# A change to a kernel

A Trainium2 kernel in Tile. Each change is traced through the code before it is run; then its result is given, and at the end why.

## The inputs

From the reference program:

~~~python
D_MODEL = 1024
BATCH = 1
SEQ = 1024
DEPTH = 1
N_MIXERS = 2
N_ATTN_LAYERS = (DEPTH + N_MIXERS - 1) // N_MIXERS
N_FOURIER_LAYERS = DEPTH // N_MIXERS
N_DIFF_HEADS = 8
DIFF_HEAD_DIM = D_MODEL // N_DIFF_HEADS // 2
DIFF_V_DIM = 2 * DIFF_HEAD_DIM
Q_BLOCK = 128
N_FOURIER_GROUPS = 4
FOURIER_GROUP_DIM = D_MODEL // N_FOURIER_GROUPS
N_EXPERT_GROUPS = 4
EXPERTS_PER_GROUP = 4
N_EXPERTS = N_EXPERT_GROUPS * EXPERTS_PER_GROUP
EXPERT_TOP_K = 2
D_EXPERT = D_MODEL // 2
N_ADA = 6
ADA_INIT_SCALE = 0.5
EPS = 1e-6
kernel_name = "hybrid_diffattn_fnet_hmoe_adaln"
_drawn_inputs = setup_inputs
def setup_inputs(seed: int = 0) -> dict:
    key = jax.random.key(seed)
    ks = jax.random.split(key, 24)
    D = D_MODEL
    def nrm(k, shape, scale):
        return jax.random.normal(k, shape, jnp.float32) * scale
    return {
        "x": nrm(ks[0], (BATCH, SEQ, D), 1.0),
        "c": nrm(ks[1], (BATCH, D), 1.0),
        "ada_w": nrm(ks[2], (DEPTH, D, N_ADA * D), ADA_INIT_SCALE * D ** -0.5),
        "ada_b": nrm(ks[3], (DEPTH, N_ADA * D), 0.02),
        "norm_mix": 1.0 + nrm(ks[4], (DEPTH, D), 0.02),
        "norm_ffn": 1.0 + nrm(ks[5], (DEPTH, D), 0.02),
        "attn_w_in": nrm(ks[6], (N_ATTN_LAYERS, D, 3 * D), D ** -0.5),
        "attn_lam_q1": nrm(ks[7], (N_ATTN_LAYERS, DIFF_HEAD_DIM), 0.1),
        "attn_lam_k1": nrm(ks[8], (N_ATTN_LAYERS, DIFF_HEAD_DIM), 0.1),
        "attn_lam_q2": nrm(ks[9], (N_ATTN_LAYERS, DIFF_HEAD_DIM), 0.1),
        "attn_lam_k2": nrm(ks[10], (N_ATTN_LAYERS, DIFF_HEAD_DIM), 0.1),
        "attn_subln": 1.0 + nrm(ks[11], (N_ATTN_LAYERS, DIFF_V_DIM), 0.02),
        "attn_w_out": nrm(ks[12], (N_ATTN_LAYERS, N_DIFF_HEADS * DIFF_V_DIM, D), (N_DIFF_HEADS * DIFF_V_DIM) ** -0.5),
        "fourier_w_in": nrm(ks[13], (N_FOURIER_LAYERS, D, D), D ** -0.5),
        "fourier_w_out": nrm(ks[14], (N_FOURIER_LAYERS, D, D), D ** -0.5),
        "router_group_w": nrm(ks[15], (DEPTH, D, N_EXPERT_GROUPS), D ** -0.5),
        "router_group_b": nrm(ks[16], (DEPTH, N_EXPERT_GROUPS), 0.01),
        "router_expert_w": nrm(ks[17], (DEPTH, D, N_EXPERT_GROUPS, EXPERTS_PER_GROUP), D ** -0.5),
        "router_expert_b": nrm(ks[18], (DEPTH, N_EXPERT_GROUPS, EXPERTS_PER_GROUP), 0.01),
        "expert_w_gate": nrm(ks[19], (DEPTH, N_EXPERTS, D, D_EXPERT), D ** -0.5),
        "expert_w_up": nrm(ks[20], (DEPTH, N_EXPERTS, D, D_EXPERT), D ** -0.5),
        "expert_w_down": nrm(ks[21], (DEPTH, N_EXPERTS, D_EXPERT, D), D_EXPERT ** -0.5),
        "norm_final": 1.0 + nrm(ks[22], (D,), 0.02),
    }
def setup_inputs(seed=0):
    import zlib
    import numpy as np
    out = dict(_drawn_inputs(seed))
    spreads = {}
    factors = {'norm_mix': 8.0,
     'norm_ffn': 5.288,
     'attn_lam_q1': 41.56,
     'attn_lam_k1': 60.744,
     'attn_lam_q2': 8.0,
     'attn_lam_k2': 8.0,
     'attn_subln': 7.882,
     'router_group_b': 8.0,
     'router_expert_b': 8.0,
     'norm_final': 8.038}
    for name, (base, spread) in spreads.items():
        noise = np.random.default_rng([zlib.crc32(name.encode()), seed]).standard_normal(out[name].shape)
        drawn = base * np.exp(spread * noise) if base else spread * noise
        out[name] = __import__('jax').numpy.asarray(drawn.astype(out[name].dtype))
    for name, factor in factors.items():
        out[name] = (out[name] * factor).astype(out[name].dtype)
    return out
~~~

## The kernel

This version passes the check below. Parts that the changes do not touch are left out, as marked.

~~~python
import concourse.bass as bass
import concourse.tile as tile
from concourse import mybir
F32 = mybir.dt.float32
F32R = mybir.dt.float32r
BF = mybir.dt.bfloat16
F16 = mybir.dt.float16
I32 = mybir.dt.int32
AF = mybir.ActivationFunctionType
OP = mybir.AluOpType
AX = mybir.AxisListType
PSUM = bass.MemoryType.PSUM
DRAM = bass.MemoryType.DRAM
P = 128
S = 1024
D = 1024
KT = D // P
TB = S // P
H = 8
DH = 64
G = 4
E = 4
NE = G * E
# ... lines 24 to 26 left out
PAD_ROWS = P
def f(ap):
    return ap.bitcast(F32)
def build(tc, x, c, ada_w, ada_b, norm_mix, norm_ffn, w_in, lq1, lk1, lq2, lk2, subln, w_out,
          rgw, rgb, rew, reb, wg, wu, wd, norm_final, out, dbg=None):
# ... lines 32 to 34 left out
    ada_w = ada_w[0]
    w_in = w_in[0].rearrange("(k p) n -> p k n", p=P)
    w_out = w_out[0].rearrange("(h p) n -> p h n", p=P)
    def bcast(row):
        return row.to_broadcast([P, row.shape[-1]])
    const = tc.alloc_tile_pool(name="const", bufs=1)
    dram = tc.alloc_tile_pool(name="dram", bufs=1, space=DRAM)
    od = dram.tile([H, P, S], F32, name="od")
    h2d = dram.tile([S + PAD_ROWS, D], F32, name="h2d")
    accd = dram.tile([S + PAD_ROWS, D], F32, name="accd")
    modd = dram.tile([4, D], F32, name="modd")
# ... lines 46 to 48 left out
    ident = const.tile([P, P], F32, name="ident")
    ones = const.tile([P, P], F32, name="ones")
    onesm = const.tile([P, P], F32, name="onesm")
    epst = const.tile([P, 1], F32, name="epst")
# ... lines 53 to 55 left out
    gcol = const.tile([P, 1], F32, name="gcol")
    nlam = const.tile([P, 1], F32, name="nlam")
    L = const.tile([P, TB, 20], F32, name="L")
    hpool = tc.alloc_tile_pool(name="hT", bufs=1)
    hH = hpool.tile([P, KT, S], F32R, name="hH", tag="hH")
    hL = hpool.tile([P, KT, S], F32R, name="hL", tag="hL")
    wpool = tc.alloc_tile_pool(name="w", bufs=2)
    WB = 2
    negd_pool = tc.alloc_tile_pool(name="negd", bufs=1)
    negd = negd_pool.tile([P, 1920], F16, name="negd")
    ps = tc.alloc_tile_pool(name="ps", bufs=1, space=PSUM)
    st = tc.alloc_tile_pool(name="start", bufs=1)
    def ps_s():
        return ps.tile([P, S], F32, name="S", bufs=2)
    def ps_mm():
        return ps.tile([P, 512], F32, name="mm", bufs=2)
    def ps_tp():
        return ps.tile([P, 4, P], F32, name="tp")
    def ps_av():
        return ps.tile([P, 512], F32, name="av")
    rows = st.tile([40, P], F32, name="rows")
    nc.sync.dma_start(rows[0:8], c.rearrange("b (k p) -> (b k) p", p=P))
# ... lines 78 to 83 stand in the diff
    xs = st.tile([P, TB, D], F32, name="xs")
    xv = x.rearrange("(t p) d -> p t d", p=P)
    for t in range(0, TB, 2):
        nc.sync.dma_start(xs[:, t:t + 2], xv[:, t:t + 2])
    NQ = 4
    QC = D // NQ
    KQ = KT // NQ
    adv = ada_w.rearrange("(k p) n -> p k n", p=P)
    aw = {}
    def load_aw(qt):
        for kh in range(2):
            a = st.tile([P, KT // 2, 2, QC], F32, name="aw", bufs=3)
            aw[qt, kh] = a
            for j in range(2):
                c0 = j * D + qt * QC
                nc.sync.dma_start(a[:, :, j], adv[:, kh * 4:kh * 4 + 4, c0:c0 + QC])
    load_aw(0)
    Q, K, V = {}, {}, {}
    WS = {}
    def load_split(h, m, lo=None, pool=None):
        raw = wpool.tile([P, KT, P], F32, name="wraw", bufs=2)
        n0 = m * D + h * P
        nc.sync.dma_start(raw, w_in[:, :, n0:n0 + P])
        nb = 1 if pool else 2
        wh = (pool or wpool).tile([P, KT, P], F32R, name="wh", bufs=nb)
        wl = (pool or wpool).tile([P, KT, P], F32R, name="wl", bufs=nb)
        nc.scalar.copy(wh, raw)
        (lo or nc.gpsimd).tensor_tensor(wl, raw, f(wh), op=OP.subtract)
        WS[h, m] = (wh, wl)
# ... lines 113 to 127 left out
    pc = ps_tp().rearrange("p a b -> p (a b)")
# ... lines 129 to 134 left out
    condc = const.tile([P, KT], F32, name="condc")
# ... lines 136 to 147 left out
    rst = st.tile([P, TB], F32, name="rst")
    for t in range(TB):
        junk = st.tile([P, D], F32, name="junk")
        nc.scalar.activation(junk, xs[:, t], AF.Square, accum_out=ss[:, t:t + 1])
        if t % 2 == 1:
            r = slice(t - 1, t + 1)
            nc.scalar.activation(rst[:, r], ss[:, r], AF.Ln, scale=1.0 / D, bias=epst)
            nc.scalar.activation(rst[:, r], rst[:, r], AF.Exp, scale=-0.5)
            for u in (t - 1, t):
                nc.gpsimd.tensor_scalar(xs[:, u], xs[:, u], rst[:, u:u + 1], None, op0=OP.mult)
    for th in range(4):
        for k in range(KT):
            if k % 2 == 0:
                pt = (ps_tp() if (k // 2) % 2 == 0 else ps_av().rearrange("p (a b) -> p a b", b=P))
            for t in range(2):
                nc.tensor.transpose(pt[:, (k % 2) * 2 + t], xs[:, th * 2 + t, k * P:(k + 1) * P], ident)
            if k % 2 == 1:
                dst = xT[:, k - 1:k + 1, th * 256:(th + 1) * 256].rearrange("p k (t q) -> p k t q", q=P)
                src = pt.rearrange("p (k t) q -> p k t q", k=2)
                if (k // 2) % 2 == 0:
                    nc.scalar.copy(dst, src)
                else:
# ... lines 170 to 176 stand in the diff
                nc.vector.tensor_scalar(macc, a, condc[:, 0:1], None, op0=OP.mult)
            else:
                nc.vector.scalar_tensor_tensor(macc, a, condc[:, k:k + 1], macc, op0=OP.mult, op1=OP.add)
        pm = ps_av()
        for j in range(2):
            for i in range(KQ):
                nc.tensor.matmul(pm[:, j * KQ + i:j * KQ + i + 1], macc[:, j, i * P:(i + 1) * P], ones[:, 0:1],
                                 start=True, stop=True)
        r = slice(qt * KQ, (qt + 1) * KQ)
        nc.vector.tensor_tensor(shcol[:, r], pm[:, 0:KQ], cols[:, 16 + qt * KQ:16 + (qt + 1) * KQ], op=OP.add)
        nc.vector.tensor_tensor(scol[:, r], pm[:, KQ:2 * KQ], cols[:, 24 + qt * KQ:24 + (qt + 1) * KQ], op=OP.add)
        nc.vector.scalar_tensor_tensor(scol[:, r], scol[:, r], 1.0, cols[:, 8 + qt * KQ:8 + (qt + 1) * KQ],
                                       op0=OP.add, op1=OP.mult)
        for k in range(qt * KQ, (qt + 1) * KQ):
            nc.scalar.activation(hH[:, k], xT[:, k], AF.Identity, scale=scol[:, k:k + 1], bias=shcol[:, k:k + 1])
            nc.gpsimd.tensor_scalar(xT[:, k], xT[:, k], scol[:, k:k + 1], shcol[:, k:k + 1], op0=OP.mult, op1=OP.add)
            nc.vector.tensor_tensor(hL[:, k], xT[:, k], f(hH[:, k]), op=OP.subtract)
    def chain_mm(pq, h, m, ch, k):
        wh, wl = WS[h, m]
        n = slice(ch * 512, (ch + 1) * 512)
        for i, (w, t) in enumerate(((wh, hH), (wh, hL), (wl, hH))):
            nc.tensor.matmul(pq, w[:, k], t[:, k, n], start=(k == 0 and i == 0), stop=(k == KT - 1 and i == 2))
            yield
    for qt in range(NQ):
# ... lines 201 to 210 stand in the diff
    at = tc.alloc_tile_pool(name="attn", bufs=1, reuse_waits="tile")
    def evac_q(h, ch, pq):
        sc = DH ** -0.5 * 2.0 ** (h + 1)
        a = at.tile([P, 2, 512], F32R, name="Q", bufs=3)
        nc.scalar.activation(a[0:64, 0], pq[0:64], AF.Copy, scale=sc)
        nc.scalar.activation(a[64:128, 1], pq[64:128], AF.Copy, scale=sc)
        nc.vector.scalar_tensor_tensor(a[64:128, 0], pq[0:64], sc, f(a[0:64, 0]), op0=OP.mult, op1=OP.subtract)
        nc.vector.scalar_tensor_tensor(a[0:64, 1], pq[64:128], sc, f(a[64:128, 1]), op0=OP.mult, op1=OP.subtract)
# ... lines 219 to 226 stand in the diff
        nc.vector.tensor_tensor(b[64:128, 2, n], pk[64:128], f(b[64:128, 0, n]), op=OP.subtract)
        nc.gpsimd.tensor_copy(b[64:128, 1, n], f(b[0:64, 0, n]))
        nc.gpsimd.tensor_copy(b[0:64, 2, n], f(b[64:128, 0, n]))
    def evac_v(h, ch, pv):
        vt = at.tile([P, 512], F32, name="vt")
        nc.scalar.copy(vt, pv)
        return vt
    def finish_v(h, ch, vt):
        pt = ps_mm()
        for i in range(4):
            nc.tensor.transpose(pt[:, i * P:(i + 1) * P], vt[:, i * P:(i + 1) * P], ident)
            yield
        v = at.tile([P, 2, 512], F32R, name="V", bufs=4)
        nc.scalar.copy(v[:, 0], pt)
# ... lines 241 to 264 stand in the diff
        for k in range(KT):
# ... lines 266 to 288 stand in the diff
        sps = [ps_s(), ps_s()]
        for m in range(2):
            for kc in range(2):
                n = slice(kc * 512, (kc + 1) * 512)
                nc.tensor.matmul(sps[m][:, n], a[:, m, q], b[:, 1 + m, n], start=True, stop=False)
        for kc in range(2):
            for m in range(2):
                n = slice(kc * 512, (kc + 1) * 512)
                r = slice(64 * m, 64 * m + 64)
                nc.tensor.matmul(sps[m][:, n], a[r, m, q], b[r, 0, n], start=False, stop=True)
        for m in range(2):
            e = at.tile([P, S], F32, name="E", bufs=4)
            mn = at.tile([P, 1], F32, name="mn", bufs=4)
            w0 = 896 - P * qb
            nc.vector.tensor_tensor_reduce(out=e, in0=sps[m], in1=negd[:, w0:w0 + S], op0=OP.add, op1=OP.min,
                                           scale=-slope, scalar=3.0e38, accum_out=mn)
            sm = at.tile([P, 1], F32, name="sm", bufs=4)
            nc.scalar.activation(e, e, AF.Exp, bias=mn, scale=-1.0, accum_out=sm)
            r = at.tile([P, 1], F32, name="r", bufs=4)
            nc.vector.reciprocal(r, sm)
            es.append(e)
            rs.append(r)
        r2 = at.tile([P, 1], F32, name="r2", bufs=4)
        nc.scalar.activation(es[0], es[0], AF.Copy, scale=rs[0])
        nc.vector.tensor_tensor(r2, rs[1], nlam, op=OP.mult)
        nc.vector.scalar_tensor_tensor(es[0], es[1], r2, es[0], op0=OP.mult, op1=OP.add)
        return es[0]
    AT = {}
    def tr(h, qb, a, kk):
        if qb % 2 == 0 and kk == 0:
            AT[h, qb // 2] = (at.tile([P, KT, 256], F32R, name="aH", bufs=2),
                              at.tile([P, KT, 256], F32R, name="aL", bufs=2))
        th, tl = AT[h, qb // 2]
        q = slice((qb % 2) * P, (qb % 2) * P + P)
        pt = ps_tp()
        for i in range(4):
            k = kk * 4 + i
            nc.tensor.transpose(pt[:, i], a[:, k * P:(k + 1) * P], ident)
        with tc.high_priority(offset=60):
# ... lines 328 to 333 stand in the diff
        for k in range(KT):
            v = V[h, k // 4]
            vk = slice((k % 4) * P, (k % 4) * P + P)
            nc.tensor.matmul(o, v[:, 0, vk], th[:, k], start=(k == 0), stop=False)
            nc.tensor.matmul(o, v[:, 0, vk], tl[:, k], start=False, stop=False)
            nc.tensor.matmul(o, v[:, 1, vk], th[:, k], start=False, stop=(k == KT - 1))
        sq = at.tile([P, 256], F32, name="sq", bufs=2)
        nc.scalar.activation(sq, o, AF.Square)
        return h, qp, po, sq
    def av_norm(h, qp, po, sq):
        o = po[:, 0:256]
        ms = po[:, 256:512]
        nc.tensor.matmul(ms, onesm, sq, start=True, stop=True)
        nc.scalar.activation(sq, ms, AF.Ln, bias=epst)
        nc.scalar.activation(sq, sq, AF.Exp, scale=-0.5)
# ... lines 349 to 524 stand in the diff
    njn = mp.tile([P, 1], F32, name="njn")
    nc.gpsimd.iota(njn, pattern=[[0, 1]], base=0, channel_multiplier=-1, allow_small_or_imprecise_dtypes=True)
    g2b = mp.tile([P, D], F32, name="g2b")
# ... lines 528 to 534 stand in the diff
        o = rtile(name, TB, 4)
        wm = rtile(name + "w", TB)
        v.tensor_tensor(o, src, mx[:, :, None].to_broadcast([P, TB, 4]), op=OP.is_equal)
        v.tensor_tensor(o, o, prib, op=OP.mult)
        v.tensor_reduce(wm, o, axis=AX.X, op=OP.max)
        v.tensor_tensor(o, o, wm[:, :, None].to_broadcast([P, TB, 4]), op=OP.is_equal)
        return o
    gl = L[:, :, 0:4]
    el = L[:, :, 4:20].rearrange("p t (g e) -> p t g e", g=G)
# ... lines 544 to 546 left out
    v.tensor_tensor(ge, gl, gmax[:, :, None].to_broadcast([P, TB, 4]), op=OP.subtract)
    nc.scalar.activation(ge, ge, AF.Exp)
    gw = rtile("gw", TB)
    v.tensor_reduce(gw, ge, axis=AX.X, op=OP.add)
# ... lines 551 to 553 left out
    v.tensor_tensor(t16, el, oGb, op=OP.mult)
    es = rtile("es", TB, E)
    v.tensor_reduce(es, t16.rearrange("p t g e -> p t e g"), axis=AX.X, op=OP.add)
# ... lines 557 to 583 left out
    ppos = mps.tile([P, TB, NE], F32, name="idx")
    nc.tensor.matmul(ppos, ut, mkb, start=True, stop=False)
    for t in range(TB - 1):
        nc.tensor.matmul(ppos[:, t + 1:], ob, mkb[:, t:t + 1].to_broadcast([P, TB - 1 - t, NE]),
                         start=False, stop=(t == TB - 2))
    pos1 = mp.tile([P, TB, NE], F32, name="pos1")
    v.scalar_tensor_tensor(pos1, ppos, 1.0, mk.rearrange("p t g e -> p t (g e)"), op0=OP.add, op1=OP.mult)
    pcnt = mps.tile([P, NE], F32, name="idx")
    for t in range(TB):
        nc.tensor.matmul(pcnt, ob, mkb[:, t], start=(t == 0), stop=(t == TB - 1))
    cnt = mp.tile([P, NE], I32, name="cnt")
    v.tensor_copy(cnt, pcnt)
    aux = mp.tile([P, TB, NE, 6], BF, name="aux")
    ti = rtile("ti", TB, NE)
    nc.gpsimd.iota(ti, pattern=[[0, TB], [0, NE]], base=0, channel_multiplier=1,
                   allow_small_or_imprecise_dtypes=True)
    v.tensor_copy(aux[:, :, :, 0], ti)
    ti2 = rtile("ti2", TB, NE)
    nc.gpsimd.iota(ti2, pattern=[[P, TB], [0, NE]], base=-S, channel_multiplier=0,
                   allow_small_or_imprecise_dtypes=True)
    v.tensor_copy(aux[:, :, :, 1], ti2)
    v.memset(aux[:, :, :, 2], 1.0)
    gr = gates.rearrange("p t g e -> p t (g e)")
    for i in range(3):
# ... lines 608 to 631 stand in the diff
        v.tensor_tensor(tt[:, :nb, 2], ax[:, :nb, 3], ax[:, :nb, 4], op=OP.add)
# ... lines 633 to 709 stand in the diff
    nfin = fp.tile([P, D], F32, name="nfin", bufs=1)
    nc.scalar.dma_start(nfin, bcast(norm_final.rearrange("(b n) -> b n", b=1)))
    for t in range(TB):
        xa = fp.tile([P, D], F32, name="xa")
        nc.sync.dma_start(xa, accd[t * P:(t + 1) * P])
        jk = fp.tile([P, D], F32, name="jk")
        s3 = fp.tile([P, 1], F32, name="s3")
        nc.scalar.activation(jk, xa, AF.Square, accum_out=s3)
        nc.scalar.activation(s3, s3, AF.Ln, scale=1.0 / D, bias=epst)
        nc.scalar.activation(s3, s3, AF.Exp, scale=-0.5)
        v.scalar_tensor_tensor(jk, xa, s3, nfin, op0=OP.mult, op1=OP.mult)
        nc.scalar.dma_start(out[t * P:(t + 1) * P], jk)
    pe_order.__exit__(None, None, None)
    fp.release()
    dram.release()
    const.release()
_INS = ["x", "c", "ada_w", "ada_b", "norm_mix", "norm_ffn", "attn_w_in", "attn_lam_q1", "attn_lam_k1",
        "attn_lam_q2", "attn_lam_k2", "attn_subln", "attn_w_out", "router_group_w", "router_group_b",
        "router_expert_w", "router_expert_b", "expert_w_gate", "expert_w_up", "expert_w_down", "norm_final"]
def kernel(**inputs):
# ... lines 730 to 734 left out
    for name in _INS:
        a = np.ascontiguousarray(inputs[name])
        arrays["in_" + name] = a
        args.append(nc.dram_tensor("in_" + name, a.shape, mybir.dt.from_np(a.dtype), kind="ExternalInput").ap())
# ... lines 739 to 743 left out
~~~

## The check

Each version is built for the chip and then run in the instruction-level simulator with its race detector on. The run must end, and the outputs must be finite and agree with the reference within bounds. A version can fail by a data race, a semaphore race, a deadlock, NaN or inf, wrong values, a read of memory that it has not written, or a refusal by the build. The simulator fills memory that was never written with NaN and refuses most reads of bytes that still belong to an earlier tile. Tile gives a tile its slot at its first write; tiles of one tag take their slots in the order in which the code first writes them, while other ready work may be reordered; a deadlock over slots is found when the kernel is built.

## Change 1, to the kernel above

~~~diff
--- before.py
+++ after.py
@@ -78,6 +78,11 @@
     nc.sync.dma_start(rows[8:16], norm_mix.rearrange("b (k p) -> (b k) p", p=P))
     nc.sync.dma_start(rows[16:32], ada_b[:, 0:2 * D].rearrange("b (k p) -> (b k) p", p=P))
     nc.sync.dma_start(rows[32:33], subln)
+    zr = st.tile([P, 256], F32, name="zr")
+    nc.gpsimd.memset(zr, 0.0)
+    for i in range(4):
+        nc.gpsimd.dma_start(h2d[S:S + PAD_ROWS, i * 256:(i + 1) * 256], zr)
+        nc.gpsimd.dma_start(accd[S:S + PAD_ROWS, i * 256:(i + 1) * 256], zr)
     lamv = st.tile([P, 4, DH], F32, name="lamv")
     for i, a in enumerate((lq1, lk1, lq2, lk2)):
         nc.scalar.dma_start(lamv[:, i], bcast(a))
@@ -170,7 +175,7 @@
                     nc.vector.tensor_copy(dst, src)
     chains = {}
     def mod_quarter(qt):
-        macc = st.tile([P, 2, QC], F32, name="macc", bufs=2)
+        macc = st.tile([P, 2, QC], F32, name="macc", bufs=1)
         for k in range(KT):
             a = aw[qt, k // 4][:, k % 4]
             if k == 0:
@@ -201,10 +206,10 @@
         mod_quarter(qt)
         if qt == 0:
             qp, vp = ps_s(), ps_s()
-            chains = {(1, 0): ps_mm(), (1, 1): ps_mm(), (0, 0): qp[:, 0:512], (0, 1): qp[:, 512:1024],
+            chains = {(1, 0): ps_mm(), (1, 1): ps_mm(), (0, 0): qp[:, 0:512],
                       (2, 0): vp[:, 0:512], (2, 1): vp[:, 512:1024]}
         for k in range(qt * KQ, (qt + 1) * KQ):
-            for (m, ch), pq in chains.items():
+            for (m, ch), pq in list(chains.items()):
                 for _ in chain_mm(pq, 0, m, ch, k):
                     pass
     st.release()
@@ -219,8 +224,8 @@
         Q[h, ch] = a
     def evac_k(h, ch, pk):
         if ch == 0:
-            K[h] = at.tile([P, 3, S], F32R, name="K", bufs=2)
-        b = K[h]
+            K[h, 0] = at.tile([P, 3, S], F32R, name="K", bufs=2)
+        b = K[h, ch] = K[h, 0]
         n = slice(ch * 512, (ch + 1) * 512)
         nc.scalar.copy(b[:, 0, n], pk)
         nc.vector.tensor_tensor(b[0:64, 1, n], pk[0:64], f(b[0:64, 0, n]), op=OP.subtract)
@@ -241,24 +246,19 @@
         nc.vector.tensor_tensor(v[:, 1], pt, f(v[:, 0]), op=OP.subtract)
         V[h, ch] = v
     def mm_gen(h, m, ch):
-        if ch == 0:
-            load_split(h, m)
         pq = ps_mm()
         for k in range(KT):
             yield from chain_mm(pq, h, m, ch, k)
         return pq
     def qkv_gen(h):
         load_split(h, 1)
+        load_split(h, 0)
         for ch in range(2):
-            pq = ps_mm()
-            for k in range(KT):
-                if ch == 0 and k == 4 and h > 1:
-                    yield from finish_v(h - 1, 1, VT[h - 1])
-                yield from chain_mm(pq, h, 1, ch, k)
+            pq = yield from mm_gen(h, 1, ch)
             evac_k(h, ch, pq)
-        for ch in range(2):
-            pq = yield from mm_gen(h, 0, ch)
-            evac_q(h, ch, pq)
+        pq = yield from mm_gen(h, 0, 0)
+        evac_q(h, 0, pq)
+        load_split(h, 2)
         pq = yield from mm_gen(h, 2, 0)
         vt = evac_v(h, 0, pq)
         pq = ps_mm()
@@ -266,23 +266,31 @@
             if k == 4:
                 yield from finish_v(h, 0, vt)
             yield from chain_mm(pq, h, 2, 1, k)
-        VT[h] = evac_v(h, 1, pq)
-    VT = {}
+        vt = evac_v(h, 1, pq)
+        pq = ps_mm()
+        for k in range(KT):
+            if k == 4:
+                yield from finish_v(h, 1, vt)
+            yield from chain_mm(pq, h, 0, 1, k)
+        evac_q(h, 1, pq)
     fill_q = []
+    now = [0]
     def fill(n):
-        while n > 0 and fill_q:
+        while n > 0 and fill_q and fill_q[0][0] <= now[0]:
             try:
-                next(fill_q[0])
+                next(fill_q[0][1])
                 n -= 1
             except StopIteration:
                 fill_q.pop(0)
-    def drain():
-        while fill_q:
-            fill(1000)
+    def until(d, key):
+        while key not in d:
+            fill(1)
     def qk(h, qb):
         ch, qo = divmod(qb, 4)
+        until(K, (h, 1))
+        until(Q, (h, ch))
         a = Q[h, ch]
-        b = K[h]
+        b = K[h, 1]
         q = slice(qo * P, (qo + 1) * P)
         slope = 2.0 ** -(h + 1)
         es, rs = [], []
@@ -328,6 +336,8 @@
             nc.scalar.copy(th[:, kk * 4:kk * 4 + 4, q], pt)
             nc.vector.tensor_tensor(tl[:, kk * 4:kk * 4 + 4, q], pt, f(th[:, kk * 4:kk * 4 + 4, q]), op=OP.subtract)
     def av(h, qp):
+        until(V, (h, 0))
+        until(V, (h, 1))
         th, tl = AT[h, qp]
         po = ps_av()
         o = po[:, 0:256]
@@ -349,176 +359,217 @@
         on = at.tile([P, 256], F32, name="on", bufs=2)
         nc.vector.scalar_tensor_tensor(on, o, gcol, sq, op0=OP.mult, op1=OP.mult)
         nc.sync.dma_start(od[h, :, qp * 256:(qp + 1) * 256], on)
-    def mod_sum(j):
-        c0 = 2 * D + j * 512
-        acc = at.tile([P, 512], F32, name="macc2")
-        for k in range(KT):
-            a = at.tile([P, 512], F32, name="aw2", bufs=2)
-            nc.sync.dma_start(a, ada_w[k * P:(k + 1) * P, c0:c0 + 512])
-            if k == 0:
-                nc.vector.tensor_scalar(acc, a, condc[:, 0:1], None, op0=OP.mult)
-            else:
-                nc.vector.scalar_tensor_tensor(acc, a, condc[:, k:k + 1], acc, op0=OP.mult, op1=OP.add)
-        bb = at.tile([1, 512], F32, name="bb", tag="aw2", bufs=2)
-        nc.sync.dma_start(bb, ada_b[:, c0:c0 + 512])
-        return acc, bb
-    def mod_row(j, acc, bb):
-        pr = ps_mm()
-        nc.tensor.matmul(pr, ones, acc, start=True, stop=True)
-        nc.vector.tensor_tensor(bb, pr[0:1], bb, op=OP.add)
-        nc.sync.dma_start(modd[j // 2:j // 2 + 1, (j % 2) * 512:(j % 2) * 512 + 512], bb)
-        yield
+    def mod_gen():
+        for j in range(8):
+            c0 = 2 * D + j * 512
+            acc = at.tile([P, 512], F32, name="macc2")
+            aws = []
+            for k in range(KT):
+                a = at.tile([P, 512], F32, name="aw2", bufs=2)
+                nc.sync.dma_start(a, ada_w[k * P:(k + 1) * P, c0:c0 + 512])
+                if k == 0:
+                    nc.vector.tensor_scalar(acc, a, condc[:, 0:1], None, op0=OP.mult)
+                else:
+                    nc.vector.scalar_tensor_tensor(acc, a, condc[:, k:k + 1], acc, op0=OP.mult, op1=OP.add)
+                yield
+            bb = at.tile([1, 512], F32, name="bb", tag="aw2", bufs=2)
+            nc.sync.dma_start(bb, ada_b[:, c0:c0 + 512])
+            pr = ps_mm()
+            nc.tensor.matmul(pr, ones, acc, start=True, stop=True)
+            nc.vector.tensor_tensor(bb, pr[0:1], bb, op=OP.add)
+            nc.sync.dma_start(modd[j // 2:j // 2 + 1, (j % 2) * 512:(j % 2) * 512 + 512], bb)
     evac_k(0, 0, chains[1, 0])
     evac_k(0, 1, chains[1, 1])
     evac_q(0, 0, chains[0, 0])
-    evac_q(0, 1, chains[0, 1])
     v0 = evac_v(0, 0, chains[2, 0])
     for _ in finish_v(0, 0, v0):
         pass
     v0 = evac_v(0, 1, chains[2, 1])
     for _ in finish_v(0, 1, v0):
         pass
+    def q1_gen():
+        pq = yield from mm_gen(0, 0, 1)
+        evac_q(0, 1, pq)
+    def post_consts():
+        cst = at.tile([P, 3, D], F32, name="K", bufs=2)
+        g1b, sh2b, s2b = (cst[:, i] for i in range(3))
+        nfb = at.tile([P, D], F32, name="V", bufs=4)
+        nc.sync.dma_start(g1b, bcast(modd[0:1]))
+        nc.sync.dma_start(sh2b, bcast(modd[1:2]))
+        nc.sync.dma_start(s2b, bcast(modd[2:3]))
+        nc.sync.dma_start(nfb, bcast(norm_ffn))
+        nc.vector.scalar_tensor_tensor(s2b, s2b, 1.0, nfb, op0=OP.add, op1=OP.mult)
+        return g1b, sh2b, s2b
+    WO = []
+    def load_wo(h):
+        if not WO:
+            WO.append(hpool.tile([P, H, D], F32R, name="woH", tag="hH"))
+            WO.append(hpool.tile([P, H, D], F32R, name="woL", tag="hL"))
+        wr = wpool.tile([P, D], F32, name="wraw", bufs=2)
+        nc.sync.dma_start(wr, w_out[:, h])
+        nc.scalar.copy(WO[0][:, h], wr)
+        nc.gpsimd.tensor_tensor(WO[1][:, h], wr, f(WO[0][:, h]), op=OP.subtract)
+    def post_gen(cst):
+        g1b, sh2b, s2b = cst
+        st = {}
+        def load(t):
+            tk = slice(t * P, (t + 1) * P)
+            orw = wpool.tile([P, H, P], F32, name="wraw", bufs=2)
+            nc.sync.dma_start(orw, od.rearrange("h p t -> p h t")[:, :, tk])
+            oH = wpool.tile([P, H, P], F32R, name="wh", bufs=2)
+            oL = wpool.tile([P, H, P], F32R, name="wl", bufs=2)
+            nc.scalar.copy(oH, orw)
+            nc.vector.tensor_tensor(oL, orw, f(oH), op=OP.subtract)
+            st[t] = [oH, oL]
+        def chunk(t, n):
+            oH, oL = st[t][:2]
+            ns = slice(n * 512, (n + 1) * 512)
+            py = ps_mm()
+            for h in range(H):
+                for s, (w, wt) in enumerate(((oH, WO[0]), (oH, WO[1]), (oL, WO[0]))):
+                    nc.tensor.matmul(py, w[:, h], wt[:, h, ns], start=(h == 0 and s == 0), stop=(h == H - 1 and s == 2))
+                    yield
+            if n == 0:
+                tg, nb = ("V", 4) if t % 2 else ("Q", 3)
+                st[t].append(at.tile([P, D], F32, name="hrow", tag=tg, bufs=nb))
+            a = st[t][2]
+            nc.vector.tensor_tensor(a[:, ns], py, g1b[:, ns], op=OP.mult)
+        def norm(t):
+            tk = slice(t * P, (t + 1) * P)
+            a, xt = st[t][2:4]
+            eng = nc.vector
+            eng.tensor_tensor(xt, xt, a, op=OP.add)
+            nc.sync.dma_start(accd[tk], xt)
+            s2 = const.tile([P, 1], F32, name="s2", bufs=2)
+            nc.scalar.activation(a, xt, AF.Square, accum_out=s2)
+            nc.scalar.activation(s2, s2, AF.Ln, scale=1.0 / D, bias=epst)
+            nc.scalar.activation(s2, s2, AF.Exp, scale=-0.5)
+            nc.vector.scalar_tensor_tensor(a, xt, s2, s2b, op0=OP.mult, op1=OP.mult)
+            eng.tensor_tensor(a, a, sh2b, op=OP.add)
+            nc.sync.dma_start(h2d[tk], a)
+        def trans(t):
+            a = st[t][2]
+            h2T = at.tile([P, KT, P], F32, name="Q", bufs=3)
+            for kk in range(2):
+                pt = ps_tp() if kk == 0 else ps_av().rearrange("p (a b) -> p a b", b=P)
+                for i in range(4):
+                    k = kk * 4 + i
+                    nc.tensor.transpose(pt[:, i], a[:, k * P:(k + 1) * P], ident)
+                    yield
+                nc.scalar.copy(h2T[:, kk * 4:kk * 4 + 4], pt)
+            st[t].append(h2T)
+        def router(t):
+            h2T = st[t][4]
+            pl = ps_tp().rearrange("p a b -> p (a b)")[:, 0:20]
+            for k in range(KT):
+                nc.tensor.matmul(pl, h2T[:, k], wr20[:, k], start=(k == 0), stop=(k == KT - 1))
+                yield
+            nc.vector.tensor_tensor(L[:, t], pl, br20, op=OP.add)
+        load(0)
+        for t in range(TB):
+            if t + 1 < TB:
+                while now[0] < 7 * 8 + 2 * ((t + 1) // 2) + 4 and now[0] < 64:
+                    yield
+                load(t + 1)
+            yield from chunk(t, 0)
+            xt = at.tile([P, D], F32, name="xt", tag="V", bufs=4)
+            nc.sync.dma_start(xt, x[t * P:(t + 1) * P])
+            st[t].append(xt)
+            if t:
+                yield from trans(t - 1)
+            yield from chunk(t, 1)
+            norm(t)
+            if t:
+                yield from router(t - 1)
+        yield from trans(TB - 1)
+        yield from router(TB - 1)
+    wr20 = const.tile([P, KT, 20], F32, name="wr20")
+    nc.scalar.dma_start(wr20[:, :, 0:4], rgw[0].rearrange("(k p) g -> p k g", p=P))
+    nc.scalar.dma_start(wr20[:, :, 4:20], rew[0].rearrange("(k p) g e -> p k (g e)", p=P))
+    br20 = const.tile([P, 20], F32, name="br20")
+    nc.scalar.dma_start(br20[:, 0:4], bcast(rgb))
+    nc.scalar.dma_start(br20[:, 4:20], bcast(reb.rearrange("b g e -> b (g e)")))
     seq = [(h, qb) for h in range(H) for qb in range(8)]
     A = {}
+    fill_q.append((0, q1_gen()))
+    for h in range(1, H):
+        fill_q.append(((h - 1) * 8 + 1, qkv_gen(h)))
+    mods = mod_gen()
     A[seq[0]] = qk(*seq[0])
-    mods = {}
     pend = None
-    post = None
+    norm_pend = None
     for i, (h, qb) in enumerate(seq):
-        if qb == 0 and h + 1 < H:
-            fill_q.append(qkv_gen(h + 1))
-            mods[h] = mod_sum(h)
-        if qb == 6 and h + 1 < H:
-            fill_q.append(mod_row(h, *mods[h]))
-        if qb == 0 and h == H - 1:
-            fill_q.append(finish_v(h, 1, VT[h]))
-        if qb == 7 and h + 1 < H:
-            fill(5)
-            drain()
+        now[0] = i
+        if h == H - 1 and qb >= 1:
+            load_wo(qb - 1)
+            if qb == 3:
+                load_wo(7)
+                cst = post_consts()
+                fill_q.append((7 * 8 + 4, post_gen(cst)))
         if i + 1 < len(seq):
             A[seq[i + 1]] = qk(*seq[i + 1])
         fill(4)
         tr(h, qb, A[h, qb], 0)
+        if norm_pend:
+            av_norm(*norm_pend)
+            norm_pend = None
         fill(5)
-        pn = None
         if pend:
-            pn = av(*pend)
+            norm_pend = av(*pend)
             pend = None
-        fill(4)
+        fill(5)
         tr(h, qb, A[h, qb], 1)
-        fill(3)
-        if pn:
-            av_norm(*pn)
-        fill(3)
+        fill(5)
+        if i >= 2:
+            for _ in range(2 if i % 4 == 0 else 1):
+                next(mods, None)
         if qb % 2 == 1:
             pend = (h, qb // 2)
-    m7 = mod_sum(7)
-    pn = av(*pend)
-    for _ in mod_row(7, *m7):
-        pass
-    av_norm(*pn)
+    now[0] = 64
+    fill(6)
+    norm_pend = av(*pend)
+    fill(12)
+    av_norm(*norm_pend)
+    fill(1 << 30)
     at.release()
     ps.release()
     negd_pool.release()
     wpool.release()
-    woH = hpool.tile([P, H, D], F32R, name="woH", tag="hH")
-    woL = hpool.tile([P, H, D], F32R, name="woL", tag="hL")
-    pp = tc.alloc_tile_pool(name="post", bufs=2)
-    pps = tc.alloc_tile_pool(name="postp", bufs=2, space=PSUM)
-    for h in range(H):
-        wr = pp.tile([P, D], F32, name="wr", bufs=3)
-        nc.sync.dma_start(wr, w_out[:, h])
-        nc.scalar.copy(woH[:, h], wr)
-        nc.vector.tensor_tensor(woL[:, h], wr, f(woH[:, h]), op=OP.subtract)
-    g1b = pp.tile([P, D], F32, name="g1b", bufs=1)
-    sh2b = pp.tile([P, D], F32, name="sh2b", bufs=1)
-    s2b = pp.tile([P, D], F32, name="s2b", bufs=1)
-    nfb = pp.tile([P, D], F32, name="nfb", bufs=1)
-    nc.scalar.dma_start(g1b, bcast(modd[0:1]))
-    nc.scalar.dma_start(sh2b, bcast(modd[1:2]))
-    nc.scalar.dma_start(s2b, bcast(modd[2:3]))
-    nc.scalar.dma_start(nfb, bcast(norm_ffn))
-    nc.vector.scalar_tensor_tensor(s2b, s2b, 1.0, nfb, op0=OP.add, op1=OP.mult)
-    wr20 = pp.tile([P, KT, 20], F32, name="wr20", bufs=1)
-    nc.scalar.dma_start(wr20[:, :, 0:4], rgw[0].rearrange("(k p) g -> p k g", p=P))
-    nc.scalar.dma_start(wr20[:, :, 4:20], rew[0].rearrange("(k p) g e -> p k (g e)", p=P))
-    br20 = pp.tile([P, 20], F32, name="br20", bufs=1)
-    nc.scalar.dma_start(br20[:, 0:4], bcast(rgb))
-    nc.scalar.dma_start(br20[:, 4:20], bcast(reb.rearrange("b g e -> b (g e)")))
-    zr = pp.tile([P, D], F32, name="zr", bufs=1)
-    nc.gpsimd.memset(zr, 0.0)
-    nc.scalar.dma_start(h2d[S:S + PAD_ROWS], zr)
-    nc.scalar.dma_start(accd[S:S + PAD_ROWS], zr)
-    for t in range(TB):
-        tk = slice(t * P, (t + 1) * P)
-        orw = pp.tile([P, H, P], F32, name="orw")
-        nc.sync.dma_start(orw, od.rearrange("h p t -> p h t")[:, :, tk])
-        xt = pp.tile([P, D], F32, name="xt")
-        nc.sync.dma_start(xt, x[tk])
-        oH = pp.tile([P, H, P], F32R, name="oH")
-        oL = pp.tile([P, H, P], F32R, name="oL")
-        nc.scalar.copy(oH, orw)
-        nc.vector.tensor_tensor(oL, orw, f(oH), op=OP.subtract)
-        py = pps.tile([P, D], F32, name="py")
-        for h in range(H):
-            for w, wt, s in ((oH, woH, 0), (oH, woL, 1), (oL, woH, 2)):
-                for n in range(2):
-                    nc.tensor.matmul(py[:, n * 512:(n + 1) * 512], w[:, h], wt[:, h, n * 512:(n + 1) * 512],
-                                     start=(h == 0 and s == 0), stop=(h == H - 1 and s == 2))
-        x1 = pp.tile([P, D], F32, name="x1")
-        nc.vector.tensor_tensor(x1, py, g1b, op=OP.mult)
-        nc.gpsimd.tensor_tensor(x1, x1, xt, op=OP.add)
-        nc.sync.dma_start(accd[tk], x1)
-        s2 = pp.tile([P, 1], F32, name="s2")
-        h2 = pp.tile([P, D], F32, name="h2")
-        nc.scalar.activation(h2, x1, AF.Square, accum_out=s2)
-        nc.scalar.activation(s2, s2, AF.Ln, scale=1.0 / D, bias=epst)
-        nc.scalar.activation(s2, s2, AF.Exp, scale=-0.5)
-        nc.vector.scalar_tensor_tensor(h2, x1, s2, s2b, op0=OP.mult, op1=OP.mult)
-        nc.gpsimd.tensor_tensor(h2, h2, sh2b, op=OP.add)
-        nc.sync.dma_start(h2d[tk], h2)
-        h2T = pp.tile([P, KT, P], F32, name="h2T")
-        for kk in range(2):
-            pt = pps.tile([P, 4, P], F32, name="pt")
-            for i in range(4):
-                k = kk * 4 + i
-                nc.tensor.transpose(pt[:, i], h2[:, k * P:(k + 1) * P], ident)
-            nc.scalar.copy(h2T[:, kk * 4:kk * 4 + 4], pt)
-        pl = pps.tile([P, 20], F32, name="pl")
-        for k in range(KT):
-            nc.tensor.matmul(pl, h2T[:, k], wr20[:, k], start=(k == 0), stop=(k == KT - 1))
-        nc.vector.tensor_tensor(L[:, t], pl, br20, op=OP.add)
-    pps.release()
-    pp.release()
     hpool.release()
-    mp = tc.alloc_tile_pool(name="moe", bufs=1)
-    mps = tc.alloc_tile_pool(name="moep", bufs=1, space=PSUM)
-    rt = tc.alloc_tile_pool(name="route", bufs=1)
+    mp = tc.alloc_tile_pool(name="moe", bufs=1, reuse_waits="tile")
+    mps = tc.alloc_tile_pool(name="moep", bufs=1, space=PSUM, reuse_waits="tile")
+    mw = tc.alloc_tile_pool(name="moew", bufs=1, reuse_waits="tile")
     WP = {}
+    NP = 12
+    NSLOT = 17
     def load_piece(e, i):
-        raw = mp.tile([P, 2048], F32, name="wraw", bufs=3)
-        if i < 4:
+        raw = mw.tile([P, 1024], F32, name="wraw", bufs=4)
+        if i < 8:
             src = (wg if i % 2 == 0 else wu)[0, e].rearrange("(k p) n -> p k n", p=P)
-            hf = i // 2
-            nc.sync.dma_start(raw.rearrange("p (k n) -> p k n", k=KT), src[:, :, hf * 256:hf * 256 + 256])
+            hf, kk = i // 4, (i // 2) % 2
+            nc.sync.dma_start(raw.rearrange("p (k n) -> p k n", k=4),
+                              src[:, kk * 4:kk * 4 + 4, hf * 256:hf * 256 + 256])
         else:
-            src = wd[0, e].rearrange("(t p) n -> p t n", p=P)
-            j = (i - 4) * 2
-            nc.sync.dma_start(raw.rearrange("p (t n) -> p t n", t=2), src[:, j:j + 2])
-        pw = mp.tile([P, 2, 2048], F32R, name="pw", bufs=NPIECE)
+            nc.sync.dma_start(raw, wd[0, e, (i - 8) * P:(i - 7) * P])
+        pw = mw.tile([P, 2, 1024], F32R, name="pw", bufs=NSLOT)
         nc.scalar.copy(pw[:, 0], raw)
         nc.vector.tensor_tensor(pw[:, 1], raw, f(pw[:, 0]), op=OP.subtract)
         WP[e, i] = pw
-    NPIECE = 8
-    iop = rt.tile([P, P], F32, name="iop")
+    loaded = [0]
+    def load_to(n):
+        while loaded[0] < min(n, NE * NP):
+            load_piece(*divmod(loaded[0], NP))
+            loaded[0] += 1
+    load_to(NP)
+    iop = mp.tile([P, P], F32, name="iop")
     nc.gpsimd.iota(iop, pattern=[[1, P]], base=0, channel_multiplier=-1, allow_small_or_imprecise_dtypes=True)
-    ut = rt.tile([P, P], BF, name="ut")
+    ut = mp.tile([P, P], BF, name="ut")
     nc.vector.tensor_scalar(ut, iop, 0.0, None, op0=OP.is_gt)
-    ob = rt.tile([P, P], BF, name="ob")
+    ob = mp.tile([P, P], BF, name="ob")
     nc.vector.memset(ob, 1.0)
     io1 = mp.tile([P, 2 * P], F32, name="io1")
     nc.gpsimd.iota(io1, pattern=[[1, 2 * P]], base=1, channel_multiplier=0, allow_small_or_imprecise_dtypes=True)
-    pri = rt.tile([P, 4], F32, name="pri")
+    pri = mp.tile([P, 4], F32, name="pri")
     nc.gpsimd.iota(pri, pattern=[[-1, 4]], base=4, channel_multiplier=0, allow_small_or_imprecise_dtypes=True)
     pj = mp.tile([P, 1], F32, name="pj")
     nc.gpsimd.iota(pj, pattern=[[0, 1]], base=S, channel_multiplier=1, allow_small_or_imprecise_dtypes=True)
@@ -528,7 +579,7 @@
     nc.scalar.dma_start(g2b, bcast(modd[3:4]))
     v = nc.vector
     def rtile(n, *shape, dt=F32):
-        return rt.tile([P] + list(shape), dt, name=n)
+        return mp.tile([P] + list(shape), dt, name=n)
     prib = pri[:, None, :].to_broadcast([P, TB, 4])
     def onehot_max(name, src, mx):
         v.tensor_reduce(mx, src, axis=AX.X, op=OP.max)
@@ -608,24 +659,26 @@
         v.tensor_copy(aux[:, :, :, 3 + i], gr)
         if i < 2:
             v.tensor_tensor(gr, gr, aux[:, :, :, 3 + i], op=OP.subtract)
-    rt.release()
     def slots(e, nb, base=None):
+        eng = nc.gpsimd if base is None else v
         oh = mp.tile([P, TB, 2 * P], BF, name="oh")
         n = nb * P
         for t in range(TB):
             pc = pos1[:, t, e:e + 1]
             if base is None:
-                v.tensor_scalar(oh[:, t, :n], io1[:, :n], pc, None, op0=OP.is_equal)
+                eng.tensor_scalar(oh[:, t, :n], io1[:, :n], pc, None, op0=OP.is_equal)
             else:
-                v.tensor_scalar(oh[:, t, :n], io1[:, :n], base, pc, op0=OP.add, op1=OP.is_equal)
+                eng.tensor_scalar(oh[:, t, :n], io1[:, :n], base, pc, op0=OP.add, op1=OP.is_equal)
+        return oh
+    def slots_mm(e, nb, oh):
         pi = mps.tile([P, 2, 6], F32, name="idx")
         for b in range(nb):
             for t in range(TB):
                 nc.tensor.matmul(pi[:, b], oh[:, t, b * P:(b + 1) * P], aux[:, t, e], start=(t == 0), stop=(t == TB - 1))
         ax = mp.tile([P, 2, 6], F32, name="ax", bufs=2)
         v.tensor_copy(ax[:, :nb], pi[:, :nb])
-        tt = mp.tile([P, 2, 4], F32, name="tt", bufs=3)
-        idx = mp.tile([P, 2], I32, name="ix", bufs=3)
+        tt = mp.tile([P, 2, 4], F32, name="tt", bufs=4)
+        idx = mp.tile([P, 2], I32, name="ix", bufs=4)
         v.tensor_scalar(tt[:, :nb, 0], ax[:, :nb, 2], njn, pj, op0=OP.mult, op1=OP.add)
         v.tensor_tensor(tt[:, :nb, 1], ax[:, :nb, 0], ax[:, :nb, 1], op=OP.add)
         v.tensor_tensor(idx[:, :nb], tt[:, :nb, 0], tt[:, :nb, 1], op=OP.add)
@@ -633,77 +686,115 @@
         v.tensor_tensor(tt[:, :nb, 3], tt[:, :nb, 2], ax[:, :nb, 5], op=OP.add)
         return idx, tt
     def gather(idx, b, tag):
-        xg = mp.tile([P, D], F32, name=tag)
+        xg = mp.tile([P, D], F32, name="xg" + tag, tag=tag)
         nc.gpsimd.indirect_dma_start(out=xg, out_offset=None, in_=h2d,
                                      in_offset=bass.IndirectOffsetOnAxis(ap=idx[:, b:b + 1], axis=0))
         return xg
-    def block(e, xg, idx, tt, b):
-        XT = mp.tile([P, 2, KT, P], F32R, name="XT")
+    def xpose(xg):
+        XT = mp.tile([P, 2, KT, P], F32R, name="XT", bufs=2)
         for kk in range(2):
-            pt = mps.tile([P, 4, P], F32, name="tp", bufs=2)
+            pt = mps.tile([P, 4, P], F32, name="xt")
             for i in range(4):
                 k = kk * 4 + i
                 nc.tensor.transpose(pt[:, i], xg[:, k * P:(k + 1) * P], ident)
+                yield
             r = slice(kk * 4, kk * 4 + 4)
             nc.scalar.copy(XT[:, 0, r], pt)
             v.tensor_tensor(XT[:, 1, r], pt, f(XT[:, 0, r]), op=OP.subtract)
+        return XT
+    def run(g):
+        try:
+            while True:
+                next(g)
+        except StopIteration as r:
+            return r.value
+    def block(e, XT, idx, tt, b, mid=None, late=None):
+        res = []
         py = mps.tile([P, D], F32, name="py")
-        for hf in range(2):
+        def gu(hf):
             pg = mps.tile([P, 2, 256], F32, name="gu", bufs=2)
-            wv = [WP[e, 2 * hf + i].rearrange("p s (k n) -> p s k n", k=KT) for i in range(2)]
             for k in range(KT):
+                wv = [WP[e, hf * 4 + (k // 4) * 2 + i].rearrange("p s (k n) -> p s k n", k=4) for i in range(2)]
                 for xi, wi in ((0, 0), (0, 1), (1, 0)):
                     for i in range(2):
-                        nc.tensor.matmul(pg[:, i], XT[:, xi, k], wv[i][:, wi, k],
+                        nc.tensor.matmul(pg[:, i], XT[:, xi, k], wv[i][:, wi, k % 4],
                                          start=(k == 0 and xi == 0 and wi == 0 and i == 0),
                                          stop=(k == KT - 1 and xi == 1 and i == 1), skip_group_check=True)
+                        yield
             sl = mp.tile([P, 256], F32, name="sl", bufs=2)
             nc.scalar.activation(sl, pg[:, 0], AF.Silu)
             v.scalar_tensor_tensor(sl, sl, tt[:, b, 3:4], pg[:, 1], op0=OP.mult, op1=OP.mult)
-            ph = mps.tile([P, 2, P], F32, name="tp", bufs=2)
+            return sl
+        def hid(sl):
+            ph = mps.tile([P, 2, P], F32, name="tp")
             for i in range(2):
                 nc.tensor.transpose(ph[:, i], sl[:, i * P:(i + 1) * P], ident)
             hT = mp.tile([P, 2, 2, P], F32R, name="hid", bufs=2)
             nc.scalar.copy(hT[:, 0], ph)
             v.tensor_tensor(hT[:, 1], ph, f(hT[:, 0]), op=OP.subtract)
-            wv = WP[e, 4 + hf].rearrange("p s (t n) -> p s t n", t=2)
+            return hT
+        def down(hf, hT):
             for i in range(2):
+                wv = WP[e, 8 + hf * 2 + i]
                 for xi, wi in ((0, 0), (0, 1), (1, 0)):
                     for n in range(2):
                         ns = slice(n * 512, (n + 1) * 512)
-                        nc.tensor.matmul(py[:, ns], hT[:, xi, i], wv[:, wi, i, ns],
+                        nc.tensor.matmul(py[:, ns], hT[:, xi, i], wv[:, wi, ns],
                                          start=(hf == 0 and i == 0 and xi == 0 and wi == 0),
                                          stop=(hf == 1 and i == 1 and xi == 1))
-        yo = mp.tile([P, D], F32, name="yo", bufs=2)
+        s0 = run(gu(0))
+        g1 = gu(1)
+        for _ in range(20):
+            next(g1)
+        h0 = hid(s0)
+        s1 = run(g1)
+        down(0, h0)
+        if mid:
+            res.append(mid())
+        h1 = hid(s1)
+        if late:
+            res.append(late())
+        down(1, h1)
+        yo = mp.tile([P, D], F32, name="yo")
         v.tensor_tensor(yo, py, g2b, op=OP.mult)
         nc.gpsimd.indirect_dma_start(out=accd, out_offset=bass.IndirectOffsetOnAxis(ap=idx[:, b:b + 1], axis=0),
                                      in_=yo, in_offset=None, compute_op=OP.add)
-    for i in range(6):
-        load_piece(0, i)
-    nxt = slots(0, 2)
-    xg0, xg1 = gather(nxt[0], 0, "xa"), gather(nxt[0], 1, "xb")
+        return res
+    ns = {0: slots_mm(0, 2, slots(0, 2))}
+    XG = {(0, 0): gather(ns[0][0], 0, "xa"), (0, 1): gather(ns[0][0], 1, "xb")}
+    ns[1] = slots_mm(1, 2, slots(1, 2))
+    XT = run(xpose(XG[0, 0]))
     bs = mp.tile([P, 1], F32, name="bs")
+    cnts = [nc.values_load(cnt[0:1, e:e + 1], min_val=0, max_val=S) for e in range(NE)]
     for e in range(NE):
-        idx, tt = nxt
-        block(e, xg0, idx, tt, 0)
-        cur1 = xg1
+        idx, tt = ns[e]
+        n = cnts[e]
+        nxt = []
         if e + 1 < NE:
-            nxt = slots(e + 1, 2)
-            xg0 = gather(nxt[0], 0, "xa")
-        n = nc.values_load(cnt[0:1, e:e + 1], min_val=0, max_val=S)
+            XG[e + 1, 0] = gather(ns[e + 1][0], 0, "xa")
+        oh = slots(e + 2, 2) if e + 2 < NE else None
+        load_to(NP * (e + 1))
+        def mid():
+            if e + 1 < NE:
+                nxt.append(run(xpose(XG[e + 1, 0])))
+        def late():
+            if e + 2 < NE:
+                ns[e + 2] = slots_mm(e + 2, 2, oh)
+        block(e, XT, idx, tt, 0, mid, late)
+        load_to(NP * (e + 1) + NSLOT - NP)
         with tc.If(n > P):
-            block(e, cur1, idx, tt, 1)
+            block(e, run(xpose(XG[e, 1])), idx, tt, 1)
             with tc.If(n > 2 * P):
                 v.memset(bs, float(2 * P))
                 with tc.For_i(2 * P, n, P):
-                    ix, tx = slots(e, 1, base=bs)
-                    xc = gather(ix, 0, "xc")
-                    block(e, xc, ix, tx, 0)
+                    ix, tx = slots_mm(e, 1, slots(e, 1, base=bs))
+                    xc = gather(ix, 0, "yo")
+                    block(e, run(xpose(xc)), ix, tx, 0)
                     v.tensor_scalar(bs, bs, float(P), None, op0=OP.add)
         if e + 1 < NE:
-            xg1 = gather(nxt[0], 1, "xb")
-            for i in range(6):
-                load_piece(e + 1, i)
+            XG[e + 1, 1] = gather(ns[e + 1][0], 1, "xb")
+            XT = nxt[0]
+    mw.release()
     mps.release()
     mp.release()
     fp = tc.alloc_tile_pool(name="fin", bufs=3)
~~~

### Trace

1. Hunks in order.
 - `zr` [P,256] moves to the start pool and zeroes the pad rows of `h2d` and `accd` by gpsimd DMAs.
 - `macc` goes to one buffer.
 - Chain `(0, 1)` leaves the start phase and becomes `q1_gen`, on an `mm` bank.
 - `K` is keyed by (h, ch).
 - `qkv_gen` is reordered to K0, K1, Q0, V0, V1, Q1, with three `load_split` calls.
 - `fill_q` entries carry a gate compared with `now[0]`; `until` replaces `drain`.
 - `mod_sum`/`mod_row` become `mod_gen`.
 - The post phase becomes `post_gen`, run inside attention on tags `Q`, `V`, `K`, `wraw`, `wh`, `wl`, `mm`, `tp`, `av`; `load_wo` writes `woH`/`woL` on tags `hH`/`hL`.
 - The expert phase gets 1024-wide pieces in 17 slots, `xpose`, `slots_mm`, and `mid`/`late` hooks.

2. Pad rows. `nc.gpsimd.memset(zr, 0.0)` precedes eight DMAs, four column blocks of 256 for each buffer, so all 1024 columns of rows S to S+127 are written. The regions stay disjoint from the later `accd[tk]` and `h2d[tk]` rows. Tile's tracked dependencies order the memset before the DMAs.

3. `macc` with one buffer: the next quarter's first write waits for the transposing matmuls into `pm`. Those read only `macc` and `ones`, and nothing else they wait for needs the next `macc`, so this costs time only.

4. Yields of `qkv_gen`. `chain_mm` yields once per matmul, 3 per k, so 24 per chain. Six chains give 144, and two `finish_v` calls give 8: 152 in all. Each loop trip calls `fill(4)`, `fill(5)`, `fill(5)`, `fill(5)`, which is 19 steps. A StopIteration does not decrement n.

5. First trips. At i=0, `q1_gen` advances 19 of 24. At i=1 it takes 5 more and ends, and 14 steps go to head 1, whose gate is 1. Over i=2..8 another 133 steps bring head 1 to 147. At i=9 the last 5 run, then 14 go to head 2 (gate 9). The pattern repeats for each head.
 `until` adds nothing: `K[h, 1]` needs 48 steps and `Q[h, 0]` 72, against at least 109 by the trip that asks. `V[h, 1]` is set at about step 140, in trip i=8h, and is first asked for by `av(h, 0)` in trip i=8h+2.

6. PSUM tag `mm` has 2 slots. Could `mod_gen` ask for a third while `pq` and the `pt` of `finish_v` are both open? Trip ends fall at steps 14, 33, 52, 71, 90, 109, 128, 147 of a head. The first `finish_v` occupies steps 109 to 112, so at i=6, 14, ..., 54 both slots are open.
 `mod_gen` takes `ps_mm()` at its nexts 9, 17, 25, 33, 41, 49, 57, 65. Its next count, one per trip from i=2 and two where i%4==0, stands at 6, 16, 26, 36, 46, 56, 66 at those trips. At i=54 it makes its 66th next, and the 65th fell at i=53. No coincidence occurs, so no slot cycle arises here.

7. `post_consts` at i=59 reads `modd[0:1]` to `modd[2:3]`. The 65th next came at i=53, so every row was written earlier in the code.

8. `woH` on tag `hH`, one slot. At i=57 `load_wo(0)` is coded before the last 5 matmuls of head 7, which still read `hH` and `hL`. Does that lock? The release of `hH` depends on all its accessors, so the copy into `woH` waits. The 5 matmuls need only `wh`, `wl` and an already held `pq`; nothing among them needs `woH`. They can issue first, and the copy follows.

9. Slots of the reused `at` tags. `cst` takes K6's slot, finished with head 6. On `V`, `V[7,0]` and `V[7,1]` stay live, leaving two: `nfb`, then `xt` of t=0. `hrow` of t=1 takes `nfb`'s slot after `s2b`, and `xt` of t=1 takes the one freed by `norm(0)`. On `Q`, `hrow` of t=0 takes an old head-6 slot. `h2T` can take that of `Q[7,0]`, last used by `qk(7, 3)`. No cycle shows.

10. When are the columns of `woH` written, and when does `post_gen` read them? The writers are `load_wo(qb - 1)` for qb≥1, plus `load_wo(7)` at qb=3:
 - i=57: h=0
 - i=58: h=1
 - i=59: h=2 and h=7
 - i=60: h=3
 - i=61: h=4
 - i=62: h=5
 - i=63: h=6

11. `fill_q.append((7 * 8 + 4, post_gen(cst)))` runs at i=59 with gate 60. Head 7 ended in i=57, so the queue's head is `post_gen`. At i=60 the first `next` runs `load(0)`. For t=0 the guard compares `now[0]` = 60 with 56+2*0+4 = 60, is false, and does not yield. `load(1)` follows, and then `chunk(0, 0)`.

12. `chunk` runs `for h in range(H)` with three matmuls per h on `w[:, h], wt[:, h, ns]`. The 19 steps of i=60 are:
 - steps 1-3: h=0
 - steps 4-6: h=1
 - steps 7-9: h=2
 - steps 10-12: h=3
 - steps 13-15: h=4
 - steps 16-18: h=5
 - step 19: h=6

 Only h=0, 1, 2, 3 and 7 of `WO` have been written by then. Step 13 reads `WO[0][:, 4]`, whose only writer, `load_wo(4)`, is coded at i=61.

13. Can Tile's ordering rescue this? It tracks accesses in code order. The later `nc.scalar.copy(WO[0][:, h], wr)` becomes a write after a read, so it waits for the matmul rather than feeding it. No gate holds `chunk` back per h: the only waiting loop is tied to `od` readiness. The matmul therefore meets bytes of the `woH` slot that `woH` never wrote and that last held `hH`. The simulator refuses such a read.

14. The guard does serve `od`: `av_norm(7, 0)` is coded at i=59, before `load(0)`. Only the weight side is uncovered. At i=61 the next steps take h=6 (from its second matmul) and h=7; h=6 is unwritten there too, since its load comes at i=63.

15. Expert phase, briefly. `load_to(12(e+1))` completes expert e before `block`; 17 slots allow 5 pieces of the next expert. `slots` with `base is None` runs on gpsimd with SBUF operands only. `xc` shares tag `yo`: its last read, in `xpose`, precedes `block`'s `yo`. Lines 113 to 127, which decide which pool holds `WS[0, 0]`, are left out.

16. Weighing: the build-time slot questions traced above close. The read of `WO[:, 4]`, `WO[:, 5]` and `WO[:, 6]` before `load_wo` is fixed by code order on every schedule. The forecast is that the run stops on a read of bytes not yet written in `woH`, before any output can be compared. A finite wrong result is the less likely form of the same fault.

Verdict before the run: it reads memory that it has not written, or goes out of bounds (chance of passing: 5 in 100).

### Result

The version deadlocked.

~~~text
DeadlockException: Deadlock detected!
Tile xgxb_8011 (needed by I-8014, InstDMACopy from kernel.py::690) is waiting for a slot of tag 'xb' of pool 'moe' (bufs=1); all of that tag's slots are held by xgxb_7138.
Tile pw_8030 (needed by I-8031, InstTensorCopy from kernel.py::555) is waiting for a slot of tag 'pw' (without tag= or offset=, a tile's tag is its name) of pool 'moew' (bufs=17); all of that tag's slots are held by pw_6933, pw_6938, pw_6943, pw_6948, pw_6953, pw_6958, pw_6963, pw_6968, pw_6973, pw_6978, pw_6983, pw_6988, pw_7619, pw_7624, pw_7629, pw_7634, pw_7639.
Tile wraw_8048 (needed by I-8049, InstDMACopy from kernel.py::553) is waiting for a slot of tag 'wraw' (without tag= or offset=, a tile's tag is its name) of pool 'moew' (bufs=4); all of that tag's slots are held by wraw_8028, wraw_8033, wraw_8038, wraw_8043.
Tile XT_7643 (needed by I-7642, BassTileConditionalBlock from kernel.py::785) is waiting for a slot of tag 'XT' (without tag= or offset=, a tile's tag is its name) of pool 'moe' (bufs=2); only 1 of that tag's slots is held (by XT_7553), but this control-flow block can't start until as many are free as its body uses.
If the tiles on a line above must be live at the same time, raise bufs= for their tag or give some of them another tag.
  line 831, in kernel: with tile.TileContext(nc) as tc:
~~~

## Trying a fix

The `XT` line of the message is the root; the `xb`, `pw` and `wraw` lines queue behind the same `tc.If(n > P)` block. The change's `mid` hook transposes the next expert's rows before that block, and `XT = nxt[0]` uses them after it, so `XT_7553` holds one of 2 slots throughout. The block's body writes two `XT` tiles, one for `XG[e, 1]` and one for `xc`, and cannot start with a single slot free. The body needs slots of its own. The main chain needs only one: `mid` comes after `run(g1)`, the last reader of the current `XT`. Splitting the two slots costs no SBUF. Steps 12 and 13 also name a fault that this build stop hid: `WO` columns 4, 5 and 6 must be loaded before `chunk`.

~~~diff
--- before.py
+++ after.py
@@ -501,8 +501,8 @@
     for i, (h, qb) in enumerate(seq):
         now[0] = i
-        if h == H - 1 and qb >= 1:
-            load_wo(qb - 1)
+        if h == H - 1 and 1 <= qb <= 4:
+            load_wo(2 * qb - 2)
+            load_wo(2 * qb - 1)
             if qb == 3:
-                load_wo(7)
                 cst = post_consts()
                 fill_q.append((7 * 8 + 4, post_gen(cst)))
@@ -691,6 +691,6 @@
                                      in_offset=bass.IndirectOffsetOnAxis(ap=idx[:, b:b + 1], axis=0))
         return xg
-    def xpose(xg):
-        XT = mp.tile([P, 2, KT, P], F32R, name="XT", bufs=2)
+    def xpose(xg, tag="XT"):
+        XT = mp.tile([P, 2, KT, P], F32R, name=tag, tag=tag, bufs=1)
         for kk in range(2):
             pt = mps.tile([P, 4, P], F32, name="xt")
@@ -784,5 +784,5 @@
         load_to(NP * (e + 1) + NSLOT - NP)
         with tc.If(n > P):
-            block(e, run(xpose(XG[e, 1])), idx, tt, 1)
+            block(e, run(xpose(XG[e, 1], "XTb")), idx, tt, 1)
             with tc.If(n > 2 * P):
                 v.memset(bs, float(2 * P))
@@ -790,5 +790,5 @@
                     ix, tx = slots_mm(e, 1, slots(e, 1, base=bs))
                     xc = gather(ix, 0, "yo")
-                    block(e, run(xpose(xc)), ix, tx, 0)
+                    block(e, run(xpose(xc, "XTb")), ix, tx, 0)
                     v.tensor_scalar(bs, bs, float(P), None, op0=OP.add)
         if e + 1 < NE:
~~~

No `XTb` tile lives across the conditional, and its two uses inside follow one another, as `XT` with one slot did in the passing kernel. `XT` for the next expert waits only for matmuls coded earlier. All eight `load_wo` calls now precede the first `chunk` at i=60. Two `wraw` tiles at i=57 may wait together for `hH`, whose remaining matmuls need no `wraw`. Later faults in the run, or the sixteen early `values_load` results, remain the main doubt. Chance of passing: 77 in 100.

The patched version passed the check.

The pass confirms that the two edits together suffice; nothing ran on a chip. The patch cures the deadlock for the check: `XTb` leaves the prefetched `XT` in place across the conditional. It gives up the second `XT` slot, so the next `XT` can be written only after the current expert's gate and up matmuls. The `load_wo` hunk was not run alone; raising the gate of `post_gen` is another place to mend that order.

## Why change 1 failed

The message gives the rule for `XT`: this control-flow block starts only when as many slots of that tag are free as its body uses. A tile made before the block and read only after it takes a slot away from that number until its readers have run. Here they cannot run first: `gu(1)` of the next expert reads `XT_7553` together with that expert's sixth weight piece, `pw_8030`. That piece waits for a slot of the current expert's pieces, which the block itself still reads. The `pw` line thus closes one cycle; PE's pinned order (`pe_order`) also keeps those matmuls behind the block.

In the earlier kernel `XT` was made and consumed inside `block`, so none lived across the conditional, and one slot was enough.

The order of `load_wo` and `chunk` has a rule too: Tile orders accesses as the code lists them, so a write coded after a read waits for the read and cannot supply it.

On a chip. The build stops while the instructions are being ordered, so no program exists and nothing reaches a chip.

The trace in hindsight. Step 15 went wrong by omission. It counted `pw` slots and the `xc`/`yo` sharing, but never counted `XT = mp.tile([P, 2, KT, P], F32R, name="XT", bufs=2)`. The printed code shows `nxt.append(run(xpose(XG[e + 1, 0])))` before `tc.If(n > P)`, `XT = nxt[0]` after it, and two `xpose` calls within it. Tile schedules a conditional as one unit; that it must find both slots free at its start is the message's rule.

Steps 10 to 13 recount correctly: `load_wo(4)` is coded at i=61, after the step of i=60 that reads it. That is a second fault in the code, but no run showed it, because the build stopped first. Step 16 wrongly ranked it first: a build deadlock comes before any simulated read. The patched version loads two heads a trip from i=57 to i=60, so all eight are coded before the first `chunk`.

To carry over. When a change prefetches a tile across a Tile conditional, add the slots of that tag held at the conditional's start by tiles that its body does not use to those its whole body uses, nested loop included, and compare the sum with `bufs`. Count tiles, up to `bufs`, even where they follow one another: the body's two `XT` tiles asked for both of 2 slots, while its two `XTb` tiles with `bufs=1` ask for one, and that version passes. Where the sum is larger, the conditional waits for the held tile's readers, so check whether those can run before it; here they need slots that only the conditional frees.
